# A change to a kernel

A Trainium2 kernel in raw Bass for eight cores. Each change is traced through the code before it is run; then its result is given, and at the end why.

## The inputs

From the reference program:

~~~python
D_MODEL = 1024
BATCH = 16
SEQ = 2048
DEPTH = 2
N_META = 16
HEAD_DIM = 64
N_Q_HEADS = D_MODEL // HEAD_DIM
N_KV_HEADS = N_Q_HEADS // 4
GQA_GROUP = N_Q_HEADS // N_KV_HEADS
WINDOW = 128
BLOCK = 128
POOL_WINDOWS = (2, 4, 8, 16)
N_POOL_GROUPS = len(POOL_WINDOWS)
POOL_GROUP_DIM = D_MODEL // N_POOL_GROUPS
D_FF = ((8 * D_MODEL // 3 + 255) // 256) * 256
N_MIXERS = 2
N_ATTN_LAYERS = (DEPTH + 1) // N_MIXERS
N_POOL_LAYERS = DEPTH // N_MIXERS
QKV_DIM = (N_Q_HEADS + 2 * N_KV_HEADS) * HEAD_DIM
RMS_EPS = 1e-6
NEG_INF = -1e30
kernel_name = 'hybrid_window_gqa_multiscale_pool_macaron'
def setup_inputs(seed: int = 0) -> dict:
    key = jax.random.key(seed)
    ks = jax.random.split(key, 16)
    nrm = jax.random.normal
    f32 = jnp.float32
    return {
        'x': nrm(ks[0], (BATCH, SEQ, D_MODEL), f32),
        'meta_tokens': nrm(ks[1], (N_META, D_MODEL), f32),
        'ffn_norm': 1.0 + 0.02 * nrm(ks[2], (DEPTH, 2, D_MODEL), f32),
        'w_gate_up': nrm(ks[3], (DEPTH, 2, D_MODEL, 2 * D_FF), f32) * D_MODEL ** -0.5,
        'w_down': nrm(ks[4], (DEPTH, 2, D_FF, D_MODEL), f32) * D_FF ** -0.5,
        'mixer_norm': 1.0 + 0.02 * nrm(ks[5], (DEPTH, D_MODEL), f32),
        'w_qkv': nrm(ks[6], (N_ATTN_LAYERS, D_MODEL, QKV_DIM), f32) * D_MODEL ** -0.5,
        'q_norm': 1.0 + 0.02 * nrm(ks[7], (N_ATTN_LAYERS, HEAD_DIM), f32),
        'k_norm': 1.0 + 0.02 * nrm(ks[8], (N_ATTN_LAYERS, HEAD_DIM), f32),
        'sink_logit': nrm(ks[9], (N_ATTN_LAYERS, N_Q_HEADS), f32),
        'w_o': nrm(ks[10], (N_ATTN_LAYERS, N_Q_HEADS * HEAD_DIM, D_MODEL), f32) * (N_Q_HEADS * HEAD_DIM) ** -0.5,
        'w_pool_in': nrm(ks[11], (N_POOL_LAYERS, D_MODEL, D_MODEL), f32) * D_MODEL ** -0.5,
        'w_pool_group': nrm(ks[12], (N_POOL_LAYERS, N_POOL_GROUPS, POOL_GROUP_DIM, POOL_GROUP_DIM), f32) * POOL_GROUP_DIM ** -0.5,
        'pool_scale': 1.0 + 0.02 * nrm(ks[13], (N_POOL_LAYERS, D_MODEL), f32),
        'w_pool_out': nrm(ks[14], (N_POOL_LAYERS, D_MODEL, D_MODEL), f32) * D_MODEL ** -0.5,
    }
~~~

## The kernel

This version passes the check below. Parts that the changes do not touch are left out, as marked.

~~~python
import numpy as np
from contextlib import ExitStack
import concourse.bass as bass
import concourse.mybir as mybir
from concourse.bass_utils import run_bass_kernel_spmd
F32 = mybir.dt.float32
BF16 = mybir.dt.bfloat16
AF = mybir.ActivationFunctionType
ALU = mybir.AluOpType
AX = mybir.AxisListType
D = 1024
SEQ = 2048
NM = 16
L = SEQ + NM
KC = 8
NJ = 22
EPS = 1e-6
MASKED = -1.0e7
SLOPES = [2.0 ** (-8.0 * (h + 1) / 16.0) for h in range(16)]
class Buf:
    __slots__ = ("name", "w", "prev", "r", "lo", "hi", "ov", "grp", "excl")
    def __init__(self, name, lo=None, hi=None, grp=None, excl=False):
        self.name = name
        self.excl = excl
        self.w = []
        self.prev = set()
        self.r = []
        self.grp = grp
        self.lo = lo
        self.hi = hi
        self.ov = []
class Op:
    __slots__ = ("idx", "eng", "thr", "fn", "dur", "deps", "sem", "inc", "nbytes", "val", "end", "done")
    def __init__(self, idx, eng, thr, fn, dur, deps, sem, inc, nbytes):
        self.idx = idx
        self.eng = eng
        self.thr = thr
        self.fn = fn
        self.dur = dur
# ... lines 40 to 46 left out
PRIO = {"C": 0, "MW": 1, "ML": 1, "MS": 2, "M": 3, "N": 4, "NL": 5, "R": 6, "S": 7, "W": 8, "F": 9}
SEMLAT = 0.15
class Rec:
    def __init__(self):
        self.ops = []
        self.bufs = []
        self.semkeys = []
    def buf(self, name, lo=None, size=None, grp=None, excl=False):
        b = Buf(name, lo, None if lo is None else lo + size, grp, excl)
        if lo is not None:
            for o in self.bufs:
                if o.lo < b.hi and b.lo < o.hi and (grp is None or o.grp != grp):
                    o.ov.append(b)
                    b.ov.append(o)
            self.bufs.append(b)
        return b
    def _add(self, eng, thr, fn, dur, reads, writes, sem, inc, nbytes, also):
        idx = len(self.ops)
        deps = set()
        for b in reads:
            deps.update(b.w)
            if b.excl:
                deps.update(r for r in b.r if self.ops[r].eng != eng)
        for b in writes:
            if also and b.w:
                deps.update(b.prev)
                deps.update(b.r)
                continue
            prev = set(b.w)
            prev.update(b.r)
            for o in b.ov:
                prev.update(o.w)
                prev.update(o.r)
            b.prev = prev
            deps.update(prev)
        op = Op(idx, eng, thr, fn, dur, deps, sem, inc, nbytes)
        self.ops.append(op)
        for b in reads:
            b.r.append(idx)
        for b in writes:
            if also and b.w:
                b.w.append(idx)
            else:
                b.w = [idx]
                b.r = []
        return op
    def op(self, eng, thr, fn, dur, reads=(), writes=(), also=False):
        return self._add(eng, thr, fn, dur, reads, writes, eng, 1, 0, also)
    def dma(self, eng, thr, semkey, items, nbytes, reads=(), writes=()):
        if semkey not in self.semkeys:
            self.semkeys.append(semkey)
        dur = (0.9 if eng == "pool" else 0.06) * len(items)
        return self._add(eng, thr, items, dur, reads, writes, semkey, 16 * len(items), nbytes, False)
    def place(self):
        ops = self.ops
        fifo = {}
        for o in ops:
            fifo.setdefault((o.eng, o.thr), []).append(o)
        pos = {k: 0 for k in fifo}
        free = {e: 0.0 for e in ("pe", "act", "dve", "pool", "sp")}
        dma_free = 0.0
        order = {e: [] for e in free}
        left = len(ops)
        cand = {}
        def start_of(k):
            i = pos[k]
            if i >= len(fifo[k]):
                return None
            o = fifo[k][i]
            t = 0.0
            for d in o.deps:
                p = ops[d]
                if not p.done:
                    return None
                e = p.end + (0.0 if p.eng == o.eng and p.eng == "pe" else SEMLAT)
                if e > t:
                    t = e
# ... lines 124 to 161 left out
    def emit(self, order, block, semobj, last):
# ... lines 163 to 183 left out
        def _(h):
            run("sp", h)
            for s, v in last.items():
                h.wait_ge(semobj[s], v)
        @block.tensor
        def _(h):
            run("pe", h)
        @block.scalar
        def _(h):
            run("act", h)
        @block.vector
        def _(h):
            run("dve", h)
        @block.gpsimd
        def _(h):
            run("pool", h)
def t_pe(*ns):
    return sum(n / 2400.0 + 0.003 for n in ns)
def t_dve(n):
    return 0.16 + n / 960.0
def t_act(n):
    return 0.2 + n / 1200.0
U0 = [(0, 400), (400, 384), (784, 256)]
U1 = [(1040, 512), (1552, 512)]
U0L = [(16, 512), (528, 512)]
def subtiles(tiles):
    t0 = tiles[0][0]
    n = sum(x for _, x in tiles)
    s = 208 if n == 1040 else 256
    return [(t0 + i, s) for i in range(0, n, s)]
def build_program(ffns=4):
    nc = bass.Bass("TRN2", target_bir_lowering=False)
    def din(name, shape):
        return nc.dram_tensor(name, list(shape), F32, kind="ExternalInput").ap()
# ... lines 218 to 233 left out
    outT = nc.dram_tensor("outT", [2, 128, KC, SEQ], F32, kind="ExternalOutput").ap()
    hd = [[nc.dram_tensor("h%d_%d" % (k, s), [128, KC, L], F32, kind="Internal").ap() for s in range(2)] for k in range(5)]
    qd = [nc.dram_tensor("q_%d" % s, [17, 128, D], BF16, kind="Internal").ap() for s in range(2)]
    R = Rec()
    with ExitStack() as st:
        ent = st.enter_context
        TOT = 212736
        sb = ent(nc.sbuf_tensor("sb", [128, TOT // 4], F32))
        ps = ent(nc.psum_tensor("ps", [128, 8, 512], F32))
        def carve(off, nbytes, dt=F32):
            a = sb[:, off // 4:(off + nbytes) // 4]
            return a.bitcast(BF16) if dt == BF16 else a
        class Area:
            def __init__(self, base):
                self.at = base
            def take(self, nbytes, dt=F32):
                off = self.at
                self.at += (nbytes + 31) // 32 * 32
                assert self.at <= TOT, (self.at, TOT)
                return off, carve(off, nbytes, dt)
        ar = Area(0)
        _, CST = ar.take(832)
        _, IDF = ar.take(512)
        _, IDB = ar.take(256, BF16)
        _, ONE = ar.take(256, BF16)
        gains = CST[:, 0:48].rearrange("p (g k) -> p g k", k=KC)
        slopeP = CST[:, 48:52]
        cbP = CST[:, 52:116].rearrange("p (g q) -> p g q", g=4)
        cvec = CST[:, 116:136]
        gq = CST[:, 136:137]
        gk = CST[:, 137:138]
        epsc = CST[:, 138:139]
        nhalf = CST[:, 139:140]
        invc = CST[:, 140:204].rearrange("p (g e) -> p g e", e=16)
        Bc = R.buf("cst")
        BPS = [R.buf("ps%d" % i, excl=True) for i in range(8)]
        XNo, XN = ar.take(KC * 1040 * 2, BF16)
        ACo, AC = ar.take(NJ * 1040 * 2, BF16)
        NW = 5
        Wt = [ar.take(5632, BF16) for _ in range(NW)]
        NR = 3
        Rt = [ar.take(4160) for _ in range(NR)]
        HNo, HN = ar.take(8192)
        NT = 3
        Tt = [ar.take(2048) for _ in range(NT)]
        SQo, SQ = ar.take(4096, BF16)
        _, RX = ar.take(1024)
        _, RY = ar.take(1024)
        BW = [R.buf("w%d" % i) for i in range(NW)]
        BR = [R.buf("r%d" % i) for i in range(NR)]
        BT = [R.buf("t%d" % i) for i in range(NT)]
        BHN, BSQ, BRX, BRY = R.buf("hn"), R.buf("sq"), R.buf("rx"), R.buf("ry")
        XNB = {}
        ACB = {}
        MIX = ar.at
        rot = {}
        def nxt(key, n):
            v = rot.get(key, 0)
            rot[key] = (v + 1) % n
            return v
        HB = {}
        def h_new(stage, s, t0, t1):
            e = (t0, t1, [R.buf("h") for _ in range(KC)])
            HB.setdefault((stage, s), []).append(e)
            return e[2]
        def h_bufs(stage, s, t0, t1, m=None):
            if stage < 0:
                return []
            out = []
            got = 0
            for a, b, bufs in HB[(stage, s)]:
                if a < t1 and t0 < b:
                    got += min(b, t1) - max(a, t0)
                    out += bufs if m is None else [bufs[m]]
            assert got == t1 - t0, (stage, s, t0, t1, got)
            return out
        def h_ap(stage, s, t0, t1):
            return xT[s, :, :, t0:t1] if stage < 0 else hd[stage][s][:, :, t0:t1]
        R.dma("sp", "C", "cst", [(CST, cst_d), (IDF, idn_d)], 150000, writes=[Bc])
        R.op("dve", "C", lambda h: h.memset(ONE, 1.0), 0.2, writes=[Bc])
        R.op("dve", "C", lambda h: h.tensor_copy(out=IDB, in_=IDF), 0.2, reads=[Bc], writes=[Bc])
        def ffn_unit(s, f, tiles, src, dst):
            t0 = tiles[0][0]
            nt = sum(n for _, n in tiles)
            subs = subtiles(tiles)
            XV = XN[:, 0:KC * nt].rearrange("p (k t) -> p k t", k=KC)
            AV = AC[:, 0:NJ * nt].rearrange("p (j t) -> p j t", j=NJ)
            kx = ("x", nt)
            if kx not in XNB:
                XNB[kx] = [R.buf("xn", XNo, KC * 1040 * 2, "xn%d" % nt) for _ in subs]
                ACB[kx] = [[R.buf("ac", ACo + 2 * (j * nt + a - t0), 2 * n, "ac%d" % nt) for a, n in tiles] for j in range(NJ)]
            bx = XNB[kx]
            for i, (a, n) in enumerate(subs):
                Hv = HN[:, 0:KC * n].rearrange("p (k t) -> p k t", k=KC)
                Sv = SQ[:, 0:KC * n].rearrange("p (k t) -> p k t", k=KC)
                R.dma("sp", "NL", "hn", [(Hv, h_ap(src, s, a, a + n))], 128 * KC * n * 4, reads=h_bufs(src, s, a, a + n), writes=[BHN])
                for q in range(2):
                    R.op("act", "N", lambda h, Hv=Hv, Sv=Sv, q=q: h.activation(out=Sv[:, 4 * q:4 * q + 4, :], in_=Hv[:, 4 * q:4 * q + 4, :], func=AF.Square),
                         t_act(4 * n), reads=[BHN], writes=[BSQ], also=q > 0)
                def mm(h, Sv=Sv, n=n):
                    for k in range(KC):
                        ins = h.matmul(ps[:, 3, :n], lhsT=ONE, rhs=Sv[:, k, :], start=(k == 0), stop=(k == KC - 1))
                    return ins
                R.op("pe", "N", mm, t_pe(*[n] * KC), reads=[BSQ, Bc], writes=[BPS[3]])
                R.op("act", "N", lambda h, n=n: h.activation(out=RX[:, :n], in_=ps[:, 3, :n], func=AF.Identity, scale=1.0 / D, bias=epsc),
                     t_act(n) + 0.1, reads=[BPS[3], Bc], writes=[BRX])
                R.op("pool", "N", lambda h, n=n: h.tensor_tensor(out=RY[:, :n], in0=RX[:, :n], in1=nhalf.to_broadcast([128, n]), op=ALU.pow),
                     0.5 + n * 0.01, reads=[BRX, Bc], writes=[BRY])
                for k in range(KC):
                    R.op("dve", "N", lambda h, k=k, a=a, n=n, Hv=Hv: h.scalar_tensor_tensor(
                        out=XV[:, k, a - t0:a - t0 + n], in0=Hv[:, k, :], scalar=gains[:, f, k:k + 1], in1=RY[:, :n], op0=ALU.mult, op1=ALU.mult),
                        t_dve(n), reads=[BHN, BRY, Bc], writes=[bx[i]], also=k > 0)
            def xbufs(a, n):
                return [bx[i] for i, (c, m) in enumerate(subs) if c < a + n and a < c + m]
            for j in range(NJ):
                w = nxt("w", NW)
                Wv = Wt[w][1][:, 0:2048].rearrange("p (g k c) -> p g k c", g=2, k=KC)
                R.dma("pool", "W", "w%d" % w, [(Wt[w][1][:, 0:2048], wgu[f, :, j, :])], 128 * 2048 * 4, writes=[BW[w]])
                for ti, (a, n) in enumerate(tiles):
                    pg = nxt("gu", 2)
                    for g in range(2):
                        def mm(h, g=g, pg=pg, a=a, n=n, Wv=Wv):
                            for k in range(KC):
                                ins = h.matmul(ps[:, 2 * pg + g, :n], lhsT=Wv[:, g, k, :], rhs=XV[:, k, a - t0:a - t0 + n], start=(k == 0), stop=(k == KC - 1))
                            return ins
                        R.op("pe", "F", mm, t_pe(*[n] * KC), reads=[BW[w]] + xbufs(a, n), writes=[BPS[2 * pg + g]])
                    t = nxt("t", NT)
                    T = Tt[t][1]
                    R.op("act", "F", lambda h, pg=pg, n=n, T=T: h.activation(out=T[:, :n], in_=ps[:, 2 * pg, :n], func=AF.Tanh, scale=0.5),
                         t_act(n), reads=[BPS[2 * pg]], writes=[BT[t]])
                    R.op("dve", "F", lambda h, pg=pg, n=n, T=T: h.scalar_tensor_tensor(out=T[:, :n], in0=T[:, :n], scalar=1.0, in1=ps[:, 2 * pg, :n], op0=ALU.add, op1=ALU.mult),
                         t_dve(n), reads=[BT[t], BPS[2 * pg]], writes=[BT[t]])
                    R.op("dve", "F", lambda h, pg=pg, n=n, T=T, j=j, a=a: h.tensor_tensor(out=AV[:, j, a - t0:a - t0 + n], in0=T[:, :n], in1=ps[:, 2 * pg + 1, :n], op=ALU.mult),
                         t_dve(n), reads=[BT[t], BPS[2 * pg + 1]], writes=[ACB[kx][j][ti]])
            hb = h_new(dst, s, t0, t0 + nt)
            for m in range(KC):
                w = nxt("w", NW)
                Wv = Wt[w][1][:, 0:2816].rearrange("p (j c) -> p j c", j=NJ)
                R.dma("pool", "W", "w%d" % w, [(Wt[w][1][:, 0:2816], wd[f, :, m, :])], 128 * 2816 * 4, writes=[BW[w]])
                r = nxt("r", NR)
                Rv = Rt[r][1][:, 0:nt]
                R.dma("sp", "R", "rl%d" % r, [(Rv, h_ap(src, s, t0, t0 + nt)[:, m, :])], 128 * nt * 4, reads=h_bufs(src, s, t0, t0 + nt, m), writes=[BR[r]])
                for ti, (a, n) in enumerate(tiles):
                    bk = nxt("dn", 3)
                    for half in range(2):
                        def mm(h, half=half, bk=bk, a=a, n=n, Wv=Wv):
                            for j in range(11 * half, 11 * half + 11):
                                ins = h.matmul(ps[:, bk, :n], lhsT=Wv[:, j, :], rhs=AV[:, j, a - t0:a - t0 + n], start=(j == 0), stop=(j == NJ - 1))
                            return ins
# ... lines 383 to 391 left out
        def mtake(area, name, nbytes, dt=F32):
            off, a = area.take(nbytes, dt)
            return a, R.buf(name, off, nbytes)
# ... lines 395 to 402 left out
        BK = [R.buf("K%d" % b, Ko, 4 * L, "K") for b in range(17)]
        BV = [R.buf("V%d" % b, Vo, 17 * 768, "V") for b in range(17)]
        aq = Area(QKV0)
        WQ, BWQ = mtake(aq, "wq", 16384, BF16)
        WQ = WQ.rearrange("p (k c) -> p k c", k=KC)
        WKV, BWKV = mtake(aq, "wkv", 8192, BF16)
        WKV = WKV.rearrange("p (k c) -> p k c", k=KC)
        HQ, BHQ = mtake(aq, "hq", KC * 272 * 4)
        SB = [mtake(aq, "sb%d" % i, 2048, BF16) for i in range(2)]
        XQ = [mtake(aq, "xq%d" % i, 2048, BF16) for i in range(2)]
        SF, BSF = mtake(aq, "sf", 2560, BF16)
        QN = [mtake(aq, "qn%d" % i, 2048, BF16) for i in range(2)]
        KN = [mtake(aq, "kn%d" % i, 1024) for i in range(2)]
        QS = [mtake(aq, "qs%d" % i, 2048, BF16) for i in range(2)]
        CX = [mtake(aq, "cx%d" % i, 128) for i in range(2)]
        CY = [mtake(aq, "cy%d" % i, 128) for i in range(2)]
        at = Area(QKV0)
        WO, BWO = mtake(at, "wo", 16384, BF16)
        WO = WO.rearrange("p (k c) -> p k c", k=KC)
        NABS, Btab = mtake(at, "nabs", 1536)
        NABS = NABS.rearrange("p (r a) -> p r a", r=3)
# ... lines 424 to 426 left out
        QT = [mtake(at, "qt%d" % i, 2048, BF16) for i in range(2)]
        TM = [mtake(at, "tm%d" % i, 6144) for i in range(2)]
        TMM, BTMM = mtake(at, "tmm", 2048)
        PT = [mtake(at, "pt%d" % i, 3072, BF16) for i in range(4)]
        PM = [mtake(at, "pm%d" % i, 1024, BF16) for i in range(2)]
        RD = [mtake(at, "rd%d" % i, 2048) for i in range(2)]
        OT, BOT = mtake(at, "ot", 8 * 272 * 2, BF16)
        RS = [mtake(at, "res%d" % i, 1088) for i in range(3)]
        BQD = [[R.buf("qd") for _ in range(17)] for _ in range(2)]
        def attention(s, first):
# ... lines 437 to 448 left out
            def load_h(a, n):
                Hv = HQ[:, 0:KC * n].rearrange("p (k t) -> p k t", k=KC)
                R.dma("sp", "ML", "hq", [(Hv, h_ap(src, s, a, a + n))], 128 * KC * n * 4, reads=h_bufs(src, s, a, a + n), writes=[BHQ])
                return Hv
            def part1(b):
# ... lines 454 to 463 left out
                xv = xq_[:, 0:KC * nk].rearrange("p (k t) -> p k t", k=KC)
                R.op("act", "M", lambda h: h.activation(out=sv, in_=Hb, func=AF.Square), t_act(8 * nk), reads=[BHQ], writes=[bsb])
                R.op("dve", "M", lambda h: h.tensor_tensor(out=xv, in0=Hb, in1=gains[:, 4, :].rearrange("p (k o) -> p k o", o=1).to_broadcast([128, KC, nk]), op=ALU.mult),
                     t_dve(8 * nk), reads=[BHQ, Bc], writes=[bxq])
                def mms(h):
                    for k in range(KC):
                        ins = h.matmul(ps[:nk, 7, 0:1], lhsT=sv[:, k, :], rhs=ONE[:, 0:1], start=(k == 0), stop=(k == KC - 1))
                    return ins
                R.op("pe", "M", mms, 0.5, reads=[bsb, Bc], writes=[BPS[7]])
                for bk, W_, bw, c0 in ((6, WKV, BWKV, 0), (4, WQ, BWQ, 0), (5, WQ, BWQ, 512)):
                    def mm(h, bk=bk, W_=W_, c0=c0):
                        for k in range(KC):
                            ins = h.matmul(ps[:nk, bk, :], lhsT=xv[:, k, :], rhs=W_[:, k, c0:c0 + 512], start=(k == 0), stop=(k == KC - 1))
                        return ins
                    R.op("pe", "M", mm, t_pe(*[512] * 8), reads=[bxq, bw], writes=[BPS[bk]])
                cx, bcx = CX[i]
                cy, bcy = CY[i]
                R.op("dve", "M", lambda h: h.tensor_scalar(out=cx[:nk, 20:21], in0=ps[:nk, 7, 0:1], scalar1=1.0 / D, scalar2=EPS, op0=ALU.mult, op1=ALU.add),
                     0.2, reads=[BPS[7]], writes=[bcx])
                R.op("dve", "M", lambda h: h.tensor_scalar(out=cx[:nk, 21:22], in0=cx[:nk, 20:21], scalar1=64.0 * EPS, scalar2=None, op0=ALU.mult),
                     0.2, reads=[bcx], writes=[bcx])
                R.op("act", "M", lambda h: h.activation(out=SF[:nk, 1024:1280], in_=ps[:nk, 6, 0:256], func=AF.Square), t_act(256), reads=[BPS[6]], writes=[BSF])
                for g in range(2):
                    R.op("act", "M", lambda h, g=g: h.activation(out=SF[:nk, 512 * g:512 * g + 512], in_=ps[:nk, 4 + g, :], func=AF.Square),
                         t_act(512), reads=[BPS[4 + g]], writes=[BSF], also=True)
                R.op("dve", "M", lambda h: h.tensor_reduce(out=cx[:nk, 0:20], in_=SF[:nk, :].rearrange("p (h d) -> p h d", d=64), axis=AX.X, op=ALU.add),
                     t_dve(1280), reads=[BSF, bcx], writes=[bcx])
                R.op("dve", "M", lambda h: h.tensor_scalar(out=cx[:nk, 0:20], in0=cx[:nk, 0:20], scalar1=cx[:nk, 21:22], scalar2=None, op0=ALU.add),
                     0.2, reads=[bcx], writes=[bcx])
                R.op("pool", "M", lambda h: h.tensor_tensor(out=cy[:nk, 0:21], in0=cx[:nk, 0:21], in1=nhalf[:nk, :].to_broadcast([nk, 21]), op=ALU.pow),
                     1.0, reads=[bcx, Bc], writes=[bcy])
                R.op("dve", "M", lambda h: h.tensor_tensor(out=cy[:nk, 0:20], in0=cy[:nk, 0:20], in1=cvec[:nk, :], op=ALU.mult),
                     0.2, reads=[bcy, Bc], writes=[bcy])
                kn, bkn = KN[i]
                qn, bqn = QN[i]
                R.op("dve", "M", lambda h: h.tensor_tensor(out=kn[:nk, :].rearrange("p (h d) -> p h d", d=64), in0=ps[:nk, 6, 0:256].rearrange("p (h d) -> p h d", d=64),
                                                           in1=cy[:nk, 16:20].rearrange("p (h o) -> p h o", o=1).to_broadcast([nk, 4, 64]), op=ALU.mult),
                     t_dve(256), reads=[BPS[6], bcy], writes=[bkn])
                R.op("act", "M", lambda h: h.activation(out=Vt[:nk, b, :, 0:3:2, :], in_=ps[:nk, 6, 256:512].rearrange("p (r x d) -> p r x d", r=2, x=2),
                                                        func=AF.Identity, scale=cy[:nk, 20:21]),
                     t_act(256) + 0.1, reads=[BPS[6], bcy], writes=[BV[b]])
                for g in range(2):
                    R.op("dve", "M", lambda h, g=g: h.tensor_tensor(
                        out=qn[:nk, 512 * g:512 * g + 512].rearrange("p (h d) -> p h d", d=64), in0=ps[:nk, 4 + g, :].rearrange("p (h d) -> p h d", d=64),
                        in1=cy[:nk, 8 * g:8 * g + 8].rearrange("p (h o) -> p h o", o=1).to_broadcast([nk, 8, 64]), op=ALU.mult),
                        t_dve(512), reads=[BPS[4 + g], bcy], writes=[bqn], also=g > 0)
            def part2(b):
                ks, nk = blocks[b]
# ... lines 512 to 516 left out
                def mk(h):
                    for r in range(2):
                        ins = h.transpose(ps[:, 6, 128 * r:128 * r + nk], kn[:nk, 128 * r:128 * r + 128], IDF[:nk, :nk])
                    return ins
                R.op("pe", "M", mk, 0.6, reads=[bkn, Bc], writes=[BPS[6]])
                tb = ps[:, 7, :].bitcast(BF16)
                def mq(h):
                    for c in range(8):
                        ins = h.transpose(tb[:, 128 * c:128 * c + nk], qn[:nk, 128 * c:128 * c + 128], IDB[:nk, :nk])
                    return ins
                R.op("pe", "M", mq, 0.7, reads=[bqn, Bc], writes=[BPS[7]])
                R.op("dve", "M", lambda h: h.tensor_scalar(out=Kt[:, :, ks:ks + nk], in0=ps[:, 6, 0:256].rearrange("p (r t) -> p r t", r=2)[:, :, 0:nk],
# ... lines 529 to 551 left out
            def scores(qb, p):
                b = qb + 1
                ks, nq = blocks[b]
                W = 4 * nq
# ... lines 556 to 567 left out
                    def mmm(h):
                        for kv in range(4):
                            ins = h.matmul(ps[32 * kv:32 * kv + 32, bk, :W], lhsT=Km[:, kv, :], rhs=qv[:, (kv // 2) * W:(kv // 2) * W + W],
                                           start=True, stop=True, tile_position=(0, 32 * kv))
                        return ins
# ... lines 573 to 586 left out
                for r, (kb, tab, btab) in enumerate(kbs):
                    kks, nk = blocks[kb]
                    bks = [4 + nxt("s", 2) for _ in range(2)]
                    def mm(h, bks=bks, kks=kks, nk=nk):
                        for x in range(2):
                            ins = h.matmul(ps[:nk, bks[x], :W], lhsT=Kt[64 * x:64 * x + 64, p, kks:kks + nk], rhs=qv[64 * x:64 * x + 64, p * W:p * W + W], start=True, stop=True)
                        return ins
# ... lines 594 to 601 left out
                for x in range(2):
                    tm, btm = TM[tms[x]]
                    pi = nxt("pt", 4)
                    pt, bpt = PT[pi]
                    out["pt"].append(pi)
                    kv = 2 * p + x
                    for g in range(4):
                        R.op("act", "M", lambda h, g=g, kv=kv, tm=tm, pt=pt: h.activation(
                            out=pt.rearrange("p (r w) -> p r w", r=3)[:, 0:nr, g * nq:(g + 1) * nq], in_=tm.rearrange("p (r w) -> p r w", r=3)[:, 0:nr, g * nq:(g + 1) * nq],
                            func=AF.Exp, scale=SLOPES[4 * kv + g]),
                            t_act(nr * nq), reads=[btm], writes=[bpt], also=g > 0)
                return out
            def pv(o):
                b, nq, p = o["b"], o["nq"], o["p"]
                W = 4 * nq
                pm, bpm = PM[o["pm"]]
                ri = nxt("rd", 2)
                rd, brd = RD[ri]
                for x in range(2):
                    kv = 2 * p + x
                    pt, bpt = PT[o["pt"][x]]
                    def mm(h, x=x, kv=kv, pt=pt):
                        h.matmul(ps[:, 6 + x, :W], lhsT=Vm[32 * kv:32 * kv + 32, :], rhs=pm[32 * kv:32 * kv + 32, :W], start=True, stop=False, tile_position=(32 * kv, 0))
                        for r, kb in enumerate(o["kbs"]):
                            nk = blocks[kb][1]
                            ins = h.matmul(ps[:, 6 + x, :W], lhsT=Vt[:nk, kb, p, x:x + 2, :].rearrange("p x d -> p (x d)"), rhs=pt[:nk, r * 512:r * 512 + W],
                                           start=False, stop=(r == len(o["kbs"]) - 1))
                        return ins
                    R.op("pe", "M", mm, t_pe(*[W] * (1 + len(o["kbs"]))), reads=[BVm, bpm, bpt] + [BV[kb] for kb in o["kbs"]], writes=[BPS[6 + x]])
                    lo = 64 * (1 - x)
                    R.op("act", "M", lambda h, x=x, lo=lo: h.activation(out=rd[lo:lo + 64, :W], in_=ps[lo:lo + 64, 6 + x, :W], func=AF.Copy),
                         t_act(W), reads=[BPS[6 + x]], writes=[brd], also=x > 0)
                R.op("dve", "M", lambda h: h.reciprocal(out=rd[:, :W], in_=rd[:, :W]), 0.16 + 8 * W / 960.0, reads=[brd], writes=[brd])
                return ri
            def fin(o, ri):
                b, nq, p = o["b"], o["nq"], o["p"]
                W = 4 * nq
                rd, brd = RD[ri]
                g0 = 0 if b < 3 else (b - 1) // 2 * 256 + 16
                ng = 272 if b < 3 else 256
                ov = OT[:, 0:8 * ng].rearrange("p (c t) -> p c t", c=8)
                a0 = blocks[b][0] - g0
                for x in range(2):
                    lo, lr = 64 * x, 64 * (1 - x)
                    first_o = x == 0 and p == 0 and (b == 0 or (b > 2 and b % 2 == 1))
                    R.op("dve", "M", lambda h, x=x, lo=lo, lr=lr: h.tensor_tensor(
                        out=ov[lo:lo + 64, 4 * p:4 * p + 4, a0:a0 + nq], in0=ps[lo:lo + 64, 6 + x, :W].rearrange("p (g a) -> p g a", g=4),
                        in1=rd[lr:lr + 64, :W].rearrange("p (g a) -> p g a", g=4), op=ALU.mult),
                        t_dve(W), reads=[BPS[6 + x], brd], writes=[BOT], also=not first_o)
                if p == 1 and b in (2, 4, 6, 8, 10, 12, 14, 16):
                    oproj(g0, ng, ov)
            def oproj(g0, ng, ov):
                hb = h_new(dst, s, g0, g0 + ng)
                for m in range(KC):
                    ri = nxt("res", 3)
                    rv, brv = RS[ri]
                    R.dma("sp", "ML", "res%d" % ri, [(rv[:, 0:ng], h_ap(src, s, g0, g0 + ng)[:, m, :])], 128 * ng * 4, reads=h_bufs(src, s, g0, g0 + ng, m), writes=[brv])
                    bk = 4 + nxt("s", 2)
                    def mm(h, m=m, bk=bk):
                        for c in range(8):
                            ins = h.matmul(ps[:, bk, :ng], lhsT=WO[:, c, 128 * m:128 * m + 128], rhs=ov[:, c, :], start=(c == 0), stop=(c == 7))
                        return ins
                    R.op("pe", "M", mm, t_pe(*[ng] * 8), reads=[BWO, BOT], writes=[BPS[bk]])
                    R.op("dve", "M", lambda h, bk=bk, rv=rv: h.tensor_tensor(out=rv[:, 0:ng], in0=ps[:, bk, :ng], in1=rv[:, 0:ng], op=ALU.add),
                         t_dve(ng), reads=[BPS[bk], brv], writes=[brv])
                    R.dma("sp", "MS", "ress%d" % ri, [(hd[dst][s][:, m, g0:g0 + ng], rv[:, 0:ng])], 128 * ng * 4, reads=[brv], writes=[hb[m]])
            work = [(qb, p) for qb in range(-1, 16) for p in range(2)]
# ... lines 669 to 682 left out
        print(MIX, aq.at, at.at, TOT)
        ap_ = Area(MIX)
        WI, BWI = mtake(ap_, "wi", 16384, BF16)
        WI = WI.rearrange("p (k c) -> p k c", k=KC)
        WP, BWP = mtake(ap_, "wp", 16384, BF16)
        WP = WP.rearrange("p (k c) -> p k c", k=KC)
        tmpo = ap_.at
        HP, BHP = mtake(ap_, "hp", KC * 430 * 4)
        XP, BXP = mtake(ap_, "xp", KC * 430 * 2, BF16)
        SP_, BSP = mtake(ap_, "sp", KC * 430 * 2, BF16)
        PLo, PL = ap_.take(KC * 414 * 2, BF16)
        BPL = [R.buf("pl%d" % i, PLo, KC * 414 * 2, "PL") for i in range(KC)]
        PX, BPX = mtake(ap_, "px", 1728)
        PY, BPY = mtake(ap_, "py", 1728)
        UU = [mtake(ap_, "u%d" % i, 1792) for i in range(2)]
        TT = [mtake(ap_, "tt%d" % i, 1792) for i in range(2)]
        PR = [mtake(ap_, "pr%d" % i, 1664) for i in range(3)]
        PS_, BPSM = mtake(ap_, "psm", 128)
        aw = Area(tmpo)
        WT, BWT = mtake(aw, "wt", 16384, BF16)
        WT = WT.rearrange("p (k c) -> p k c", k=KC)
        WG, BWG = mtake(aw, "wg", 4096, BF16)
        WG = WG.rearrange("p (k c) -> p k c", k=KC)
        SC, BSC = mtake(aw, "sc", 4096)
        def poolmix(s):
            src, dst = 3, 4
            R.dma("pool", "MW", "pwt", [(WT, wpiT_d)], 128 * 8192 * 4, writes=[BWT])
            R.dma("pool", "MW", "pwg", [(WG, wpg_d)], 128 * 2048 * 4, writes=[BWG])
            R.dma("sp", "ML", "psc", [(SC, scb_d)], 128 * 4096, writes=[BSC])
            R.dma("pool", "MW", "pwp", [(WP, wpo_d)], 128 * 8192 * 4, writes=[BWP])
            for m in range(KC):
                for gg in range(2):
                    bk = 4 + nxt("p", 4)
                    def mm(h, m=m, gg=gg, bk=bk):
                        for g2 in range(2):
                            g = 2 * gg + g2
                            for kk in range(2):
                                ins = h.matmul(ps[:, bk, 256 * g2:256 * g2 + 256], lhsT=WT[:, 2 * g + kk, 128 * m:128 * m + 128], rhs=WG[:, 2 * g + kk, :],
                                               start=(kk == 0), stop=(kk == 1))
                        return ins
                    R.op("pe", "M", mm, t_pe(*[256] * 4), reads=[BWT, BWG], writes=[BPS[bk]])
                    R.op("dve", "M", lambda h, m=m, gg=gg, bk=bk: h.tensor_tensor(out=WI[:, m, 512 * gg:512 * gg + 512], in0=ps[:, bk, :], in1=SC[:, 512 * gg:512 * gg + 512], op=ALU.mult),
                         t_dve(512), reads=[BPS[bk], BSC], writes=[BWI], also=m + gg > 0)
            outs = [(0, 413), (413, 826), (826, 1239), (1239, 1652), (1652, 2064)]
            for o0, o1 in outs:
                no = o1 - o0
                i0, i1 = max(0, o0 - 8), min(L, o1 + 8)
                n = i1 - i0
                Hv = HP[:, 0:KC * n].rearrange("p (k t) -> p k t", k=KC)
                Sv = SP_[:, 0:KC * n].rearrange("p (k t) -> p k t", k=KC)
                Xv = XP[:, 0:KC * n].rearrange("p (k t) -> p k t", k=KC)
                Pv = PL[:, 0:KC * no].rearrange("p (k t) -> p k t", k=KC)
                R.dma("sp", "ML", "hp", [(Hv, h_ap(src, s, i0, i1))], 128 * KC * n * 4, reads=h_bufs(src, s, i0, i1), writes=[BHP])
                for q in range(4):
                    R.op("act", "M", lambda h, q=q, Hv=Hv, Sv=Sv: h.activation(out=Sv[:, 2 * q:2 * q + 2, :], in_=Hv[:, 2 * q:2 * q + 2, :], func=AF.Square),
                         t_act(2 * n), reads=[BHP], writes=[BSP], also=q > 0)
                bk = 4 + nxt("p", 4)
                def mms(h, bk=bk, n=n, Sv=Sv):
                    for k in range(KC):
                        ins = h.matmul(ps[:, bk, :n], lhsT=ONE, rhs=Sv[:, k, :], start=(k == 0), stop=(k == KC - 1))
                    return ins
                R.op("pe", "M", mms, t_pe(*[n] * 8), reads=[BSP, Bc], writes=[BPS[bk]])
                R.op("act", "M", lambda h, bk=bk, n=n: h.activation(out=PX[:, :n], in_=ps[:, bk, :n], func=AF.Identity, scale=1.0 / D, bias=epsc),
                     t_act(n) + 0.1, reads=[BPS[bk], Bc], writes=[BPX])
                R.op("pool", "M", lambda h, n=n: h.tensor_tensor(out=PY[:, :n], in0=PX[:, :n], in1=nhalf.to_broadcast([128, n]), op=ALU.pow),
                     0.5 + n * 0.01, reads=[BPX, Bc], writes=[BPY])
                for k in range(KC):
                    R.op("dve", "M", lambda h, k=k, n=n, Hv=Hv, Xv=Xv: h.scalar_tensor_tensor(
                        out=Xv[:, k, :], in0=Hv[:, k, :], scalar=gains[:, 5, k:k + 1], in1=PY[:, :n], op0=ALU.mult, op1=ALU.mult),
                        t_dve(n), reads=[BHP, BPY, Bc], writes=[BXP], also=k > 0)
                for ch in range(KC):
                    g = ch // 2
                    hw = 1 << g
                    ui = ch % 2
                    U, bu = UU[ui]
                    bk = 4 + nxt("p", 4)
                    def mm(h, ch=ch, bk=bk, n=n, Xv=Xv):
                        for k in range(KC):
                            ins = h.matmul(ps[:, bk, :n], lhsT=WI[:, k, 128 * ch:128 * ch + 128], rhs=Xv[:, k, :], start=(k == 0), stop=(k == KC - 1))
                        return ins
                    R.op("pe", "M", mm, t_pe(*[n] * 8), reads=[BWI, BXP], writes=[BPS[bk]])
                    x0 = 8 + i0 - o0
                    if x0 > 0:
                        R.op("dve", "M", lambda h, U=U: h.memset(U[:, 0:8], 0.0), 0.1, writes=[bu])
                    if o1 == L:
                        R.op("dve", "M", lambda h, U=U, no=no: h.memset(U[:, 8 + no:16 + no], 0.0), 0.1, writes=[bu])
                    R.op("act", "M", lambda h, U=U, x0=x0, n=n, bk=bk: h.activation(out=U[:, x0:x0 + n], in_=ps[:, bk, :n], func=AF.Copy),
                         t_act(n), reads=[BPS[bk]], writes=[bu])
                    cur, bcur = U, bu
                    w_ = 1
                    lv = 0
                    ln = no + 16
                    while w_ <= hw:
                        T, bt = TT[lv % 2]
                        ln -= w_
                        R.op("dve", "M", lambda h, cur=cur, T=T, w_=w_, ln=ln: h.tensor_tensor(out=T[:, 0:ln], in0=cur[:, 0:ln], in1=cur[:, w_:w_ + ln], op=ALU.add),
                             t_dve(ln), reads=[bcur], writes=[bt])
                        cur, bcur = T, bt
                        w_ *= 2
# ... lines 782 to 798 left out
                for m in range(KC):
# ... lines 800 to 802 left out
                    bk = 4 + nxt("p", 4)
                    def mm(h, m=m, bk=bk, no=no, Pv=Pv):
                        for c in range(8):
                            ins = h.matmul(ps[:, bk, :no], lhsT=WP[:, c, 128 * m:128 * m + 128], rhs=Pv[:, c, :], start=(c == 0), stop=(c == 7))
                        return ins
# ... lines 808 to 811 left out
        def ffn(s, f):
            src = (-1, 1, 2, 4)[f]
            dst = (0, 2, 3, 5)[f]
            for tiles in ((U0L if f == 3 else U0), U1):
                ffn_unit(s, f, tiles, src, dst)
# ... lines 817 to 832 left out
        sems = {k: ent(nc.semaphore("s_" + k)) for k in ["pe", "act", "dve", "pool", "sp"]}
        for k in R.semkeys:
            sems[k] = ent(nc.semaphore("d_" + k))
# ... lines 836 to 845 left out
_CACHE = {}
def _fm(v):
    return np.ascontiguousarray(v.reshape(KC, 128).T)
def _wfm(w):
    return np.ascontiguousarray(w.reshape(KC, 128, -1).transpose(1, 0, 2))
# ... lines 851 to 873 left out
def kernel(x, meta_tokens, ffn_norm, w_gate_up, w_down, mixer_norm, w_qkv, q_norm, k_norm,
# ... lines 875 to 903 left out
    cst[:, 136] = np.tile(np.asarray(q_norm[0], f), 2)
    cst[:, 137] = np.tile(np.asarray(k_norm[0], f), 2)
# ... lines 906 to 936 left out
~~~

## The check

Each version is built for the chip and then run in the instruction-level simulator with its race detector on. The run must end, and the outputs must be finite and agree with the reference within bounds. A version can fail by a data race, a semaphore race, a deadlock, NaN or inf, wrong values, a read of memory that it has not written, or a refusal by the build. The simulator fills memory that was never written with NaN and refuses most reads of bytes that still belong to an earlier tile.

## Change 1, to the kernel above

~~~diff
--- before.py
+++ after.py
@@ -95,7 +95,7 @@
     def dma(self, eng, thr, semkey, items, nbytes, reads=(), writes=()):
         if semkey not in self.semkeys:
             self.semkeys.append(semkey)
-        dur = (0.9 if eng == "pool" else 0.06) * len(items)
+        dur = (0.6 if eng == "pool" else 0.06) * len(items)
         return self._add(eng, thr, items, dur, reads, writes, semkey, 16 * len(items), nbytes, False)
     def place(self):
         ops = self.ops
@@ -277,12 +277,12 @@
         NT = 3
         Tt = [ar.take(2048) for _ in range(NT)]
         SQo, SQ = ar.take(4096, BF16)
-        _, RX = ar.take(1024)
-        _, RY = ar.take(1024)
+        RA = [(ar.take(32)[1], R.buf("ra")) for _ in range(2)]
+        RB = [(ar.take(32)[1], R.buf("rb")) for _ in range(2)]
         BW = [R.buf("w%d" % i) for i in range(NW)]
         BR = [R.buf("r%d" % i) for i in range(NR)]
         BT = [R.buf("t%d" % i) for i in range(NT)]
-        BHN, BSQ, BRX, BRY = R.buf("hn"), R.buf("sq"), R.buf("rx"), R.buf("ry")
+        BHN, BSQ = R.buf("hn"), R.buf("sq")
         XNB = {}
         ACB = {}
         MIX = ar.at
@@ -312,6 +312,28 @@
         R.dma("sp", "C", "cst", [(CST, cst_d), (IDF, idn_d)], 150000, writes=[Bc])
         R.op("dve", "C", lambda h: h.memset(ONE, 1.0), 0.2, writes=[Bc])
         R.op("dve", "C", lambda h: h.tensor_copy(out=IDB, in_=IDF), 0.2, reads=[Bc], writes=[Bc])
+        def rms_rows(Sv, n, bk, thr, bsq, bh):
+            nb = -(-n // 128)
+            m = n // nb if n % nb == 0 else 128
+            blk = [(i * m, min(m, n - i * m)) for i in range(nb)]
+            i = nxt("rr", 2)
+            ra, bra = RA[i]
+            rb, brb = RB[i]
+            def mm(h):
+                for j, (a, w) in enumerate(blk):
+                    for k in range(KC):
+                        ins = h.matmul(ps[:w, bk, 508 + j:509 + j], lhsT=Sv[:, k, a:a + w], rhs=ONE[:, 0:1], start=(k == 0), stop=(k == KC - 1))
+                return ins
+            R.op("pe", thr, mm, 0.5 * nb, reads=[bsq, Bc], writes=[BPS[bk]])
+            R.op("dve", thr, lambda h: h.tensor_scalar(out=ra[:, 0:nb], in0=ps[:, bk, 508:508 + nb], scalar1=1.0 / D, scalar2=EPS, op0=ALU.mult, op1=ALU.add),
+                 0.2, reads=[BPS[bk]], writes=[bra])
+            R.op("pool", thr, lambda h: h.tensor_tensor(out=rb[:, 0:nb], in0=ra[:, 0:nb], in1=nhalf.to_broadcast([128, nb]), op=ALU.pow),
+                 0.6 + 0.15 * nb, reads=[bra, Bc], writes=[brb])
+            def mt(h):
+                for j, (a, w) in enumerate(blk):
+                    ins = h.transpose(ps[:, bk, a:a + w], rb[:w, j:j + 1].to_broadcast([w, 128]), IDF[:w, :w])
+                return ins
+            R.op("pe", thr, mt, 0.25 * nb, reads=[brb, Bc], writes=[BPS[bk]])
         def ffn_unit(s, f, tiles, src, dst):
             t0 = tiles[0][0]
             nt = sum(n for _, n in tiles)
@@ -330,19 +352,11 @@
                 for q in range(2):
                     R.op("act", "N", lambda h, Hv=Hv, Sv=Sv, q=q: h.activation(out=Sv[:, 4 * q:4 * q + 4, :], in_=Hv[:, 4 * q:4 * q + 4, :], func=AF.Square),
                          t_act(4 * n), reads=[BHN], writes=[BSQ], also=q > 0)
-                def mm(h, Sv=Sv, n=n):
-                    for k in range(KC):
-                        ins = h.matmul(ps[:, 3, :n], lhsT=ONE, rhs=Sv[:, k, :], start=(k == 0), stop=(k == KC - 1))
-                    return ins
-                R.op("pe", "N", mm, t_pe(*[n] * KC), reads=[BSQ, Bc], writes=[BPS[3]])
-                R.op("act", "N", lambda h, n=n: h.activation(out=RX[:, :n], in_=ps[:, 3, :n], func=AF.Identity, scale=1.0 / D, bias=epsc),
-                     t_act(n) + 0.1, reads=[BPS[3], Bc], writes=[BRX])
-                R.op("pool", "N", lambda h, n=n: h.tensor_tensor(out=RY[:, :n], in0=RX[:, :n], in1=nhalf.to_broadcast([128, n]), op=ALU.pow),
-                     0.5 + n * 0.01, reads=[BRX, Bc], writes=[BRY])
+                rms_rows(Sv, n, 3, "N", BSQ, BHN)
                 for k in range(KC):
                     R.op("dve", "N", lambda h, k=k, a=a, n=n, Hv=Hv: h.scalar_tensor_tensor(
-                        out=XV[:, k, a - t0:a - t0 + n], in0=Hv[:, k, :], scalar=gains[:, f, k:k + 1], in1=RY[:, :n], op0=ALU.mult, op1=ALU.mult),
-                        t_dve(n), reads=[BHN, BRY, Bc], writes=[bx[i]], also=k > 0)
+                        out=XV[:, k, a - t0:a - t0 + n], in0=Hv[:, k, :], scalar=gains[:, f, k:k + 1], in1=ps[:, 3, :n], op0=ALU.mult, op1=ALU.mult),
+                        t_dve(n), reads=[BHN, BPS[3], Bc], writes=[bx[i]], also=k > 0)
             def xbufs(a, n):
                 return [bx[i] for i, (c, m) in enumerate(subs) if c < a + n and a < c + m]
             for j in range(NJ):
@@ -491,7 +505,7 @@
                 R.op("dve", "M", lambda h: h.tensor_scalar(out=cx[:nk, 0:20], in0=cx[:nk, 0:20], scalar1=cx[:nk, 21:22], scalar2=None, op0=ALU.add),
                      0.2, reads=[bcx], writes=[bcx])
                 R.op("pool", "M", lambda h: h.tensor_tensor(out=cy[:nk, 0:21], in0=cx[:nk, 0:21], in1=nhalf[:nk, :].to_broadcast([nk, 21]), op=ALU.pow),
-                     1.0, reads=[bcx, Bc], writes=[bcy])
+                     3.7, reads=[bcx, Bc], writes=[bcy])
                 R.op("dve", "M", lambda h: h.tensor_tensor(out=cy[:nk, 0:20], in0=cy[:nk, 0:20], in1=cvec[:nk, :], op=ALU.mult),
                      0.2, reads=[bcy, Bc], writes=[bcy])
                 kn, bkn = KN[i]
@@ -631,7 +645,7 @@
                     lo = 64 * (1 - x)
                     R.op("act", "M", lambda h, x=x, lo=lo: h.activation(out=rd[lo:lo + 64, :W], in_=ps[lo:lo + 64, 6 + x, :W], func=AF.Copy),
                          t_act(W), reads=[BPS[6 + x]], writes=[brd], also=x > 0)
-                R.op("dve", "M", lambda h: h.reciprocal(out=rd[:, :W], in_=rd[:, :W]), 0.16 + 8 * W / 960.0, reads=[brd], writes=[brd])
+                R.op("dve", "M", lambda h: h.reciprocal(out=rd[:, :W], in_=rd[:, :W]), 0.16 + 0.006 * W, reads=[brd], writes=[brd])
                 return ri
             def fin(o, ri):
                 b, nq, p = o["b"], o["nq"], o["p"]
@@ -692,8 +706,6 @@
         SP_, BSP = mtake(ap_, "sp", KC * 430 * 2, BF16)
         PLo, PL = ap_.take(KC * 414 * 2, BF16)
         BPL = [R.buf("pl%d" % i, PLo, KC * 414 * 2, "PL") for i in range(KC)]
-        PX, BPX = mtake(ap_, "px", 1728)
-        PY, BPY = mtake(ap_, "py", 1728)
         UU = [mtake(ap_, "u%d" % i, 1792) for i in range(2)]
         TT = [mtake(ap_, "tt%d" % i, 1792) for i in range(2)]
         PR = [mtake(ap_, "pr%d" % i, 1664) for i in range(3)]
@@ -737,19 +749,11 @@
                     R.op("act", "M", lambda h, q=q, Hv=Hv, Sv=Sv: h.activation(out=Sv[:, 2 * q:2 * q + 2, :], in_=Hv[:, 2 * q:2 * q + 2, :], func=AF.Square),
                          t_act(2 * n), reads=[BHP], writes=[BSP], also=q > 0)
                 bk = 4 + nxt("p", 4)
-                def mms(h, bk=bk, n=n, Sv=Sv):
-                    for k in range(KC):
-                        ins = h.matmul(ps[:, bk, :n], lhsT=ONE, rhs=Sv[:, k, :], start=(k == 0), stop=(k == KC - 1))
-                    return ins
-                R.op("pe", "M", mms, t_pe(*[n] * 8), reads=[BSP, Bc], writes=[BPS[bk]])
-                R.op("act", "M", lambda h, bk=bk, n=n: h.activation(out=PX[:, :n], in_=ps[:, bk, :n], func=AF.Identity, scale=1.0 / D, bias=epsc),
-                     t_act(n) + 0.1, reads=[BPS[bk], Bc], writes=[BPX])
-                R.op("pool", "M", lambda h, n=n: h.tensor_tensor(out=PY[:, :n], in0=PX[:, :n], in1=nhalf.to_broadcast([128, n]), op=ALU.pow),
-                     0.5 + n * 0.01, reads=[BPX, Bc], writes=[BPY])
+                rms_rows(Sv, n, bk, "M", BSP, BHP)
                 for k in range(KC):
-                    R.op("dve", "M", lambda h, k=k, n=n, Hv=Hv, Xv=Xv: h.scalar_tensor_tensor(
-                        out=Xv[:, k, :], in0=Hv[:, k, :], scalar=gains[:, 5, k:k + 1], in1=PY[:, :n], op0=ALU.mult, op1=ALU.mult),
-                        t_dve(n), reads=[BHP, BPY, Bc], writes=[BXP], also=k > 0)
+                    R.op("dve", "M", lambda h, k=k, n=n, Hv=Hv, Xv=Xv, bk=bk: h.scalar_tensor_tensor(
+                        out=Xv[:, k, :], in0=Hv[:, k, :], scalar=gains[:, 5, k:k + 1], in1=ps[:, bk, :n], op0=ALU.mult, op1=ALU.mult),
+                        t_dve(n), reads=[BHP, BPS[bk], Bc], writes=[BXP], also=k > 0)
                 for ch in range(KC):
                     g = ch // 2
                     hw = 1 << g
~~~

### Trace

**Step 1. Hunks in order.**
- `dma`: the Pool issue cost goes from 0.9 to 0.6; only `dur` changes.
- Allocation: `RX`, `RY`, `BRX`, `BRY` go; `RA`, `RB` come, two slots of 32 bytes each, with bufs `ra`, `rb`.
- `rms_rows` is new: PE sums into columns 508.. of bank `bk`, DVE scales them into `ra`, Pool takes pow into `rb`, PE transposes into columns 0..n-1 of the same bank.
- `ffn_unit`: calls it on bank 3; the eight DVE products read `ps[:, 3, :n]`.
- `part1`: the cost of one Pool op becomes 3.7.
- `pv`: the cost of the reciprocal changes.
- Pool areas: `PX`, `PY` are removed, so `UU` and later tiles move down.
- `poolmix`: calls `rms_rows` on a bank from 4 to 7; its products read that bank.

**Step 2. Costs and order.** Could new durations produce a cycle or an unordered pair? `_add` builds `deps` from earlier indices only, and `place` receives FIFOs in index order. Increasing index is therefore always a possible order, and durations do not enter `deps`. The parts of `place` and `emit` that are left out are not touched. No dependence is altered by the three cost changes.

**Step 3. Space.** 2048 bytes go and 4 × 32 = 128 come, so `MIX` drops by 1920 bytes and stays a multiple of 32. The pool area drops a further 3456. Overlaps among moved tiles are recomputed from `lo` and `hi` in `R.buf`. `RA` and `RB` have disjoint bytes below `MIX`, so their bufs need no overlap list. Every printed use of RX, RY, PX and PY is removed.

**Step 4. Shapes in the FFN.** `subtiles(U0)` has n = 1040, so s = 208. In `rms_rows`, nb = -(-208 // 128) = 2, m = 104, blk = [(0,104),(104,104)]. PE writes `ps[:104, 3, 508:509]` and `ps[:104, 3, 509:510]`. For U0L and U1, s = 256, nb = 2, m = 128, and all 128 partitions are written.

**Step 5. Shapes in the pool mixer.** First trip: i0 = 0, i1 = 421, n = 421, nb = 4, 421 % 4 = 1, so m = 128 and widths are 128, 128, 128, 37. Middle trips: n = 429, last width 45. Last trip: 1644 to 2064, n = 420, m = 105. The transposes end at column 429 at most and the sums start at 508, so they do not overlap. The bank ends at column 512, and 508 + 4 = 512 fits.

**Step 6. Accumulation bits.** Does the second block's `start` damage the first? The Trainium skill page on PSUM says that a first matmul clears bits, not data, over the bank and the written quadrants. Block 0 finishes its eight matmuls before block 1 starts, and nothing adds to block 0 later. The data in column 508 survive.

**Step 7. Order on the bank.** PE `mm` writes `BPS[bk]`; DVE reads it through `reads=[BPS[bk]]`; Pool reads `bra`; PE `mt` reads `brb` and writes `BPS[bk]`, which collects the DVE read. The eight products list `BPS[3]` or `BPS[bk]` as read. The next gate/up matmul into bank 3 takes those reads from `b.r`. The removed ACT read takes its wait with it, but the waits through `BPS[bk]` replace it. No collision between PE and DVE remains open.

**Step 8. Operand rules.** Pool touches only `ra`, `rb` and `nhalf`, all in SBUF. The product has one PSUM tensor input, `in1`, and an SBUF `in0`. The transpose takes fp32 `rb[:w, j:j+1]` broadcast to [w, 128] and `IDF[:w, :w]`, giving [128, w] fp32: element [p, t] is rb[t, j], the per-token factor on every partition. The closures bind `bk`, `blk`, `ra` and `rb` per call of `rms_rows`, and the pool lambda binds `bk=bk`. The mathematics for the used rows is right.

**Step 9. Who wrote what DVE reads?** The next line is `ra[:, 0:nb]` from `in0=ps[:, bk, 508:508 + nb]`, with all 128 partitions. On the first U0 subtile, PE has written partitions 0 to 103 of columns 508 and 509. Who writes partitions 104 to 127 there? Within the first unit nothing writes bank 3 ahead of the `N` ops: the `C` ops and the `NL` load write SBUF. The unit's own F matmuls wait for `xbufs`, so they come after, and with n = 400, 384 and 256 they end at column 400. `ffn` visits U0 before U1 for f = 0, so a 512-column write of bank 3 cannot precede the first normalisation. Attention uses banks 4 to 7 and down projections banks 0 to 2. Those 24 partitions are unwritten at the first DVE read.

**Step 10. Does anything hide this?** The later transpose uses `rb[:w, ...]`, w = 104, so the unread rows never reach XV. The values are therefore harmless to the output, but the DVE instruction itself names the unwritten words. The written bits for quadrant 96 to 127 may be set by the matmul, since they are per quadrant and column, yet the PSUM page says the inactive partitions' data stay untouched. Under the check, those words hold the NaN fill. The attention code limits its analogue to `[:nk]`; this one does not.

**Step 11. The same read in the pool mixer.** On trip one, column 511 is written on 37 partitions. The remaining rows may hold older WI products, since those matmuls fill 512 columns of banks 4 to 7. They are written bytes, possibly negative, and pow could yield NaN in unused rows. This is later and secondary.

**Step 12. Weighing.** Order, space and used values hold. The unwritten PSUM read in the first FFN subtile occurs on every schedule and comes before any output. It would be met as a read of never-written memory; NaN on the way is the neighbouring label. The remaining doubt is whether the simulator tolerates it, since the lanes are discarded. The forecast is a failure at the first `tensor_scalar` of `rms_rows`.

Verdict before the run: it reads memory that it has not written, or goes out of bounds (chance of passing: 14 in 100).

### Result

The version read memory that it had not written, or went out of bounds.

~~~text
RuntimeError: Attempt to read data for psum tensor ps (id: 1) accessed memory that's partially uninitialized
~~~

## Trying a fix

Step 9 found this fault: the message's tensor `ps` is read by `ra[:, 0:nb]` on 128 partitions, while blocks of 104 leave partitions 104 to 127 unwritten. Step 11 names the same slip for the short last block; DVE and Pool both need the written rows only.

~~~diff
--- before.py
+++ after.py
@@ -326,8 +326,14 @@
                 return ins
             R.op("pe", thr, mm, 0.5 * nb, reads=[bsq, Bc], writes=[BPS[bk]])
-            R.op("dve", thr, lambda h: h.tensor_scalar(out=ra[:, 0:nb], in0=ps[:, bk, 508:508 + nb], scalar1=1.0 / D, scalar2=EPS, op0=ALU.mult, op1=ALU.add),
-                 0.2, reads=[BPS[bk]], writes=[bra])
-            R.op("pool", thr, lambda h: h.tensor_tensor(out=rb[:, 0:nb], in0=ra[:, 0:nb], in1=nhalf.to_broadcast([128, nb]), op=ALU.pow),
-                 0.6 + 0.15 * nb, reads=[bra, Bc], writes=[brb])
+            nf = n // m
+            parts = [(0, nf, m)]
+            if nf < nb:
+                parts.append((nf, nb, n - nf * m))
+            for c0, c1, w in parts:
+                R.op("dve", thr, lambda h, c0=c0, c1=c1, w=w: h.tensor_scalar(out=ra[:w, c0:c1], in0=ps[:w, bk, 508 + c0:508 + c1], scalar1=1.0 / D, scalar2=EPS, op0=ALU.mult, op1=ALU.add),
+                     0.2, reads=[BPS[bk]], writes=[bra], also=c0 > 0)
+            for c0, c1, w in parts:
+                R.op("pool", thr, lambda h, c0=c0, c1=c1, w=w: h.tensor_tensor(out=rb[:w, c0:c1], in0=ra[:w, c0:c1], in1=nhalf[:w, :].to_broadcast([w, c1 - c0]), op=ALU.pow),
+                     0.6 + 0.15 * (c1 - c0), reads=[bra, Bc], writes=[brb], also=c0 > 0)
             def mt(h):
                 for j, (a, w) in enumerate(blk):
~~~

Every row that DVE reads is now a row that the sums wrote: 104 or 128 in the FFN, 128 plus 37 or 45, or 105, in the pool mixer. Pool reads only rows that DVE wrote, and `mt` reads only those. The second op of a pair uses `also`, so the transpose collects both. Space is unchanged. What remains is a fault in the broadcast transpose or in left-out lines that the first stop hid. Chance of passing: 83 in 100.

The patched version passed the check.

The pass confirms that reading only the written rows ends the stop, and that no second fault lay behind it in this check; the patched version was not run on a chip. It cures the fault, and every hunk of the change stays. It gives up the single DVE and Pool op on tiles of 421 and 429 tokens, which now take two each. No run tested the short-block part alone. No further place shows the slip.

## Why change 1 failed

The rule, from the message and the stated check, is that every byte an input operand of a DVE op names must have been written, whether or not its result is used. On a chip the extra rows stay in their own partitions and `rb[:w, j:j+1]` leaves them out, so by the code only the checker objects (not run). The old kernel used `lhsT=ONE`, which filled all 128 partitions of `:n`.

The trace in hindsight. The forecast was right, by the real cause. Step 9 decided it, and steps 4 and 5 supply widths that recount correctly. The result settles the doubt in step 12: the simulator refuses the read although the lanes are discarded, and it does so before any NaN is reported. Step 11's second concern, stale rows in column 511 read in `poolmix`, is absent from the patched version, where the short last block is read on its own 37 or 45 rows. Step 2 leaned on the left-out `place` and `emit`, which neither the change nor the patch alters.

To carry over. Compare the partitions and columns that were written with those the next instruction reads, for every tile size, and above all where a block does not fill 128 partitions. Here the move from an all-ones [128, 128] stationary operand to per-token rows in PSUM brought such blocks in.
